# A change to a kernel

A Trainium2 kernel in raw Bass. Each change is traced through the code before it is run; then its result is given, and at the end why.

## The inputs

From the reference program:

~~~python
D_MODEL = 1024
BATCH = 1
SEQ = 512
DEPTH = 2
GRID_W = 64
N_HEADS = 16
N_KV_HEADS = 4
HEAD_DIM = D_MODEL // N_HEADS
GROUP = N_HEADS // N_KV_HEADS
Q_BLOCK = 128
ROPE_THETA = 10000.0
ATTN_QKV = N_HEADS * HEAD_DIM + 2 * N_KV_HEADS * HEAD_DIM
GLA_HEADS = 4
GLA_DK = D_MODEL // 2 // GLA_HEADS
GLA_DV = D_MODEL // GLA_HEADS
GLA_QK = GLA_HEADS * GLA_DK
GLA_V = GLA_HEADS * GLA_DV
GATE_RANK = 16
GATE_TAU = 16.0
GLA_CHUNK = 64
GLA_IN = 2 * GLA_QK + 2 * GLA_V + 2 * GATE_RANK
D_FF = 4 * D_MODEL
N_MIXERS = 2
N_ATTN = (DEPTH + 1) // 2
N_GLA = DEPTH // 2
EPS = 1e-6
DEPTH_2 = 1
CHUNK = 64
HEAD_DIM_2 = 64
A_HEADS = 4
A_LEFT_CHUNKS = 8
A_MAX_REL = 128
B_HEADS = 4
C_HEADS = 4
IDX_HEADS = 4
IDX_DIM = 64
TOPK_MAX = 256
N_BRANCH = 3
MIX_W = 256
D_FF_2 = 2816
CONV_W = 3
NEG = -1e30
N_IN = sum(COL_SIZES)
_drawn_inputs = setup_inputs
def setup_inputs(seed=0):
    out = dict(first_inputs(seed))
    for name, value in second_inputs(seed + 1).items():
        if name != "x":
            out[name + "_2"] = value
    return out
def setup_inputs(seed=0):
    import zlib
    import numpy as np
    out = dict(_drawn_inputs(seed))
    spreads = {}
    factors = {'attn_q_norm': 5.477,
     'attn_k_norm': 5.869,
     'b_ada_2': 2.711,
     'b_gate_2': 27.701,
     'rel_table_2': 4.588,
     'conv_b_2': 8.0,
     'gla_b_gate': 2.755}
    for name, (base, spread) in spreads.items():
        noise = np.random.default_rng([zlib.crc32(name.encode()), seed]).standard_normal(out[name].shape)
        drawn = base * np.exp(spread * noise) if base else spread * noise
        out[name] = __import__('jax').numpy.asarray(drawn.astype(out[name].dtype))
    for name, factor in factors.items():
        out[name] = (out[name] * factor).astype(out[name].dtype)
    return out
~~~

## The kernel

This version passes the check below. Parts that the changes do not touch are left out, as marked.

~~~python
from contextlib import ExitStack
import numpy as np
import concourse.bass as bass
import concourse.mybir as mybir
F32 = mybir.dt.float32
F32R = mybir.dt.float32r
ALU = mybir.AluOpType
ACT = mybir.ActivationFunctionType
AX = mybir.AxisListType.X
P = 128
S = 512
D = 1024
KT = D // P
TT = S // P
# ... lines 15 to 55 left out
def build(nc, xT_d, wb_d, ada_d, prm_d, con_d, rope_d, gup_d, rel_d, sel_d, out_d, upto=99):
    with ExitStack() as ctx:
# ... lines 58 to 173 left out
        def next_hi(act, b, slot):
            if not (isinstance(b, int) and b >= N_BLOCKS):
                split_hi(act, b, slot)
        def next_lo(dve, b, slot):
            if not (isinstance(b, int) and b >= N_BLOCKS):
                split_lo(dve, b, slot)
# ... lines 180 to 283 left out
        def act_proj(act, i, b0, n, src, bank):
            for j in range(4):
                b = b0 + j
                next_hi(act, b + 2, b % 2)
                act.wait_ge(proj_ev, 4 * i + j + 1)
                act_square(act, n, j, src)
        def dve_proj(dve, i, b0, dst, add):
            for j in range(4):
# ... lines 292 to 298 left out
                next_lo(dve, b + 2, b % 2)
        class Attention:
            def __init__(self, name, heads, causal, wide, nmax, total, rinv, ph, pl, th, tl):
# ... lines 302 to 304 left out
                self.S, self.top, self.exp, self.ri, self.hi, self.lo, self.T, self.th_c, self.tl_c, self.PV, self.oh, self.ol = (
# ... lines 306 to 308 left out
        def pe_attend(pe, A, u0, u1, operands, values_of, first, second=None, third=None, fill=None):
            def scores(u):
                head, qt = divmod(u, TT)
                if u == u0:
                    first()
                if u >= 2:
                    pe.wait_ge(A.exp if not A.causal else A.top, u - 1)
# ... lines 316 to 329 left out
            def values(u):
                head, c = divmod(u, TT)
                if u == u0 and third is not None:
# ... lines 333 to 350 left out
            for s in range(u0, u1 + lag):
                if s < u1:
                    scores(s)
                if s == u0 + 1 and second is not None:
                    second()
                if u0 <= s - 3 < u1:
# ... lines 357 to 359 left out
                if u0 <= s - lag < u1:
                    values(s - lag)
        def act_attend(act, A, u0, u1, source, dst, beside=None):
            def probs(u):
                act.wait_ge(A.top, u + 1)
                if u >= 3 and not A.causal:
                    act.wait_ge(A.lo, u - 2)
                n = A.tiles(u) * P
                act.activation(p_s[:, u % 3, 0:n], source(u), ACT.Exp, bias=A.nmax[:, u:u + 1],
                               accum_out=A.total[:, u:u + 1]).then_inc(A.exp, 1)
            def hi(u):
                act.wait_ge(A.ri, u + 1)
                if u >= 2:
                    act.wait_ge(A.T, u - 1)
                n = A.tiles(u) * P
                act.activation(A.ph[:, u % 2, 0:n], p_s[:, u % 3, 0:n], ACT.Copy, scale=A.rinv[:, u:u + 1]).then_inc(A.hi, 1)
            def turned(u):
                act.wait_ge(A.T, u + 1)
                head, qt = divmod(u, TT)
                n = A.tiles(u)
                if A.wide:
                    if qt == 0 and head >= 2:
                        act.wait_ge(A.PV, TT * (head - 1))
                    act.activation(A.th[:, head % 2, :, qt * P:(qt + 1) * P], ps[:, 2 + u % 2, :].rearrange("p (c q) -> p c q", q=P).bitcast(F32), ACT.Copy).then_inc(A.th_c, 1)
                else:
                    if u >= 2:
                        act.wait_ge(A.PV, u - 1)
                    act.activation(A.th[:, u % 2, 0:n * P], ps[:, 2 + u % 2, 0:n * P], ACT.Copy).then_inc(A.th_c, 1)
            def out(head):
                r = slice(64 * (head % 2), 64 * (head % 2) + 64)
                act.wait_ge(A.PV, TT * (head + 1))
                act.activation(dst(head)[0][r], ps[r, head % 2, :], ACT.Copy).then_inc(A.oh, 1)
            lag = 9 if A.wide else 6
            for s in range(u0, u1 + lag):
                if s < u1:
                    probs(s)
                if u0 <= s - 1 < u1:
                    hi(s - 1)
                if u0 <= s - 4 < u1:
                    turned(s - 4)
                if u0 <= s - lag < u1 and (s - lag) % TT == TT - 1:
                    out((s - lag) // TT)
                if beside is not None:
                    beside(s)
        def dve_attend(dve, A, u0, u1, top, dst, beside=None):
            def rinv(u):
                dve.wait_ge(A.exp, u + 1)
                dve.reciprocal(A.rinv[:, u:u + 1], A.total[:, u:u + 1]).then_inc(A.ri, 1)
            def lo(u):
                dve.wait_ge(A.hi, u + 1)
                dve.wait_ge(A.ri, u + 1)
                if u >= 2:
                    dve.wait_ge(A.T, u - 1)
                n = A.tiles(u) * P
                dve.scalar_tensor_tensor(out=A.pl[:, u % 2, 0:n], in0=p_s[:, u % 3, 0:n], scalar=A.rinv[:, u:u + 1],
                                         in1=A.ph[:, u % 2, 0:n].bitcast(F32), op0=ALU.mult, op1=ALU.subtract).then_inc(A.lo, 1)
            def turned(u):
                dve.wait_ge(A.T, u + 1)
                head, qt = divmod(u, TT)
                n = A.tiles(u)
                if A.wide:
                    if qt == 0 and head >= 2:
                        dve.wait_ge(A.PV, TT * (head - 1))
                    dve.tensor_copy(A.tl[:, head % 2, :, qt * P:(qt + 1) * P], ps[:, 4 + u % 2, :].rearrange("p (c q) -> p c q", q=P)).then_inc(A.tl_c, 1)
                else:
                    if u >= 2:
                        dve.wait_ge(A.PV, u - 1)
                    dve.tensor_copy(A.tl[:, u % 2, 0:n * P], ps[:, 4 + u % 2, 0:n * P]).then_inc(A.tl_c, 1)
            def out(head):
                r = slice(64 * (head % 2), 64 * (head % 2) + 64)
                dve.wait_ge(A.oh, head + 1)
                hi, low = dst(head)
                dve.tensor_tensor(low[r], ps[r, head % 2, :], hi[r].bitcast(F32), ALU.subtract).then_inc(A.ol, 1)
            lag = 9 if A.wide else 6
            for s in range(u0, u1 + lag):
                if s < u1:
                    top(s)
                if u0 <= s - 1 < u1:
                    rinv(s - 1)
                if u0 <= s - 2 < u1:
                    lo(s - 2)
                if u0 <= s - 4 < u1:
                    turned(s - 4)
                if u0 <= s - lag < u1 and (s - lag) % TT == TT - 1:
                    out((s - lag) // TT)
                if beside is not None:
                    beside(s)
# ... lines 447 to 481 left out
        def attn_act(act):
# ... lines 483 to 494 left out
            for j in range(N_QKV):
# ... lines 496 to 507 left out
                next_hi(act, b + 2, b % 2)
# ... lines 509 to 511 left out
            act_attend(act, A1, 0, A1.n, lambda u: ps[:, 6 + u % 2, :], lambda h: (h_hi[:, h // 2], h_lo[:, h // 2]))
        def attn_dve(dve):
# ... lines 514 to 535 left out
            for j in range(N_QKV):
# ... lines 537 to 541 left out
                next_lo(dve, b + 2, b % 2)
                for i in AUX_AFTER.get(j, []):
                    rope(i)
            def top(u):
                dve.wait_ge(A1.S, u + 1)
                dve.tensor_reduce(A1.nmax[:, u:u + 1], ps[:, 6 + u % 2, :], AX, ALU.max, negate=True).then_inc(A1.top, 1)
            dve_attend(dve, A1, 0, A1.n, top, lambda h: (h_hi[:, h // 2], h_lo[:, h // 2]))
# ... lines 549 to 554 left out
        def mlp_out(pe, i, u, par, b, slot, after=None):
# ... lines 556 to 568 left out
        def mlp_pe(pe, i, b0, n, after_norm=None):
# ... lines 570 to 597 left out
        def mlp_act(act, i, b0, n):
# ... lines 599 to 610 left out
            next_hi(act, b0 + 2 * u + 3, (b0 + 1) % 2)
# ... lines 612 to 638 left out
        def mlp_dve(dve, i, b0):
# ... lines 640 to 650 left out
            next_lo(dve, b0 + 2 * u + 3, (b0 + 1) % 2)
# ... lines 652 to 733 left out
        def gla_act(act, b0):
# ... lines 735 to 752 left out
            for j in range(N_GLA):
# ... lines 754 to 766 left out
                next_hi(act, b + 2, b % 2)
# ... lines 768 to 793 left out
        def gla_dve(dve, b0):
# ... lines 795 to 816 left out
            for j in range(N_GLA):
                b = b0 + j
                next_lo(dve, b + 2, b % 2)
# ... lines 820 to 930 left out
        X = Attention("x", 12, True, False, mx["x_nmax"], mx["x_sum"], mx["x_rinv"], mx["x_ph"], mx["x_pl"], mx["x_th"], mx["x_tl"])
# ... lines 932 to 950 left out
        def x_dst(head):
            t = (head % 4) // 2 + 2 * (head // 4)
            return mx["x_yhi"][:, t], mx["x_ylo"][:, t]
        def mix_pe(pe, b0):
            def rotate(a):
                pe.wait_ge(x_raw, a + 1)
                if a >= 1:
                    pe.wait_ge(x_rot, a)
                for i in range(2):
                    last = pe.matmul(ps[:, 4 + i, :], mat(ROT_B), mx["x_g"][:, i * S:(i + 1) * S], start=True, stop=True)
                last.then_inc(x_aux, 1)
            def blk(j):
                b, pair = b0 + j, X_PAIR.get(j, j % 2)
                if 2 <= j < 5:
                    pe.wait_ge(x_raw, j - 1)
                elif j == 7:
                    pe.wait_ge(X.top, 4 * TT)
                elif j == 9:
                    pe.wait_ge(X.ol, 4)
                elif j >= 5:
                    pe.wait_ge(x_ev, j - 4)
                if j == 3:
                    pe_token_block(pe, b, b % 2, 1, width=136, count=False)
                    for k in range(KT):
                        last = three(pe, ps[:, 6, :], wtile(b % 2, k * 256 + P), (h_hi[:, k, :], h_lo[:, k, :]), k == 0, k == KT - 1)
                    last.then_inc(block_done, 1)
                elif j in (6, 9):
                    pe_token_block(pe, b, b % 2, pair)
                else:
                    pe_block(pe, b, b % 2, HH, pair, rows=40 if j == 0 else None)
            def negatives():
                pe.wait_ge(sel_in, 16)
                pe.wait_ge(f_row, 1)
                for h in range(4):
                    pe.matmul(ps[:, 4 + h, :], con[0:4, RESET + h * P:RESET + (h + 1) * P], CUM, start=True, stop=True).then_inc(f_pe, 1)
            blk(0)
            blk(1)
            rotate(0)
            blk(2)
            rotate(1)
            blk(3)
            rotate(2)
            pe.wait_ge(x_rot, 3)
            pe.wait_ge(f_raw, 1)
            for i, (qt, h) in enumerate(SCORES):
                if i >= 4:
                    pe.wait_ge(i_relu, i - 3)
                r = slice(64 * (h % 2), 64 * (h % 2) + 64)
                pe.matmul(ps[:, 4 + i % 4, 0:(qt + 1) * P], mx["x_qi"][r, h // 2, qt * P:(qt + 1) * P], mx["x_ki"][r, 0, 0:(qt + 1) * P],
                          start=True, stop=True).then_inc(i_S, 1)
            blk(4)
            blk(5)
            pe.wait_ge(i_relu, len(SCORES))
            pe_attend(pe, X, 0, 4 * TT, x_operands, x_values, first=lambda: pe.wait_ge(x_ev, 3), second=lambda: blk(6),
                      third=lambda: pe.wait_ge(x_ev, 4), fill=lambda: blk(7))
            pe.wait_ge(X.ol, 4)
            pe.wait_ge(x_ev, 5)
            negatives()
            blk(8)
            pe.wait_ge(x_ready, 2)
            pe.wait_ge(f_neg, 4)
            pe_attend(pe, X, 4 * TT, 12 * TT, x_operands, x_values, first=lambda: pe.wait_ge(x_ev, 6), second=lambda: blk(9),
                      third=lambda: pe.wait_ge(x_ev, 7))
        def mix_act(act, b0):
            def tokens(i, n0, n1):
                return pair_(i).rearrange("p a (b n) -> p (a b) n", n=256)[:, :, n0:n1]
            def take(j):
                b = b0 + j
                act.wait_ge(block_done, b + 1)
                if j < 3:
                    if j >= 1:
                        act.wait_ge(x_rot, j)
                    act.activation(two(mx["x_g"][:]), pair_(X_PAIR.get(j, j % 2)), ACT.Copy).then_inc(x_raw, 1)
                elif j == 3:
                    act.activation(mx["c_vh"][:], tokens(1, 0, P), ACT.Copy)
                    act.activation(mx["c_wi"][:], tokens(1, 132, 136), ACT.Copy, scale=0.5).then_inc(x_hi, 1)
                    act.activation(F_LOG, ps[0:4, 6, :], ACT.Identity, bias=pc("b_forget")[0:4]).then_inc(f_raw, 1)
                    act.wait_ge(f_raw, 1)
                    alink(act, act.activation(CUM, F_LOG, ACT.Abs))
                    alink(act, act.activation(CUM, CUM, ACT.Exp, scale=-1.0))
                    act.activation(CUM, CUM, ACT.Ln, bias=1.0).then_inc(f_soft, 1)
                elif j in (6, 9):
                    act.activation(mx["b_vh"][:], tokens(X_PAIR.get(j, j % 2), 0, 256), ACT.Copy).then_inc(x_hi, 1)
                else:
# ... lines 1035 to 1041 stand in the diff
                    act.activation(mx["c_kh"][:] if a == 0 else mx["c_qh"][:],
                                   two(mx["x_rot"][:])[:, 0:1 if a == 0 else 2, :], ACT.Copy).then_inc(x_chi, 1)
                if j == 3:
                    for i, (qt, h) in enumerate(SCORES):
                        act.wait_ge(i_S, i + 1)
                        if i >= 3:
                            act.wait_ge(i_acc, i - 2)
                        n = (qt + 1) * P
                        act.activation(trow[:, i % 3, 0:n], ps[:, 4 + i % 4, 0:n], ACT.Relu, scale=HD ** -0.5).then_inc(i_relu, 1)
                if j == 7:
# ... lines 1052 to 1064 stand in the diff
            def rope(a):
                dve.wait_ge(x_aux, a + 1)
                if a == 0:
                    dve.wait_ge(rope2_in, 32)
                if a == 2:
                    dve.wait_ge(x_ready, 1)
                for i in range(2):
                    g = mx["x_g"][:, i * S:(i + 1) * S]
                    dve.tensor_tensor(g, g, mx["x_cos"][:], ALU.mult)
                    ins = dve.tensor_tensor(mx["x_rot"][:, i * S:(i + 1) * S], ps[:, 4 + i, :], mx["x_sin"][:], ALU.mult)
                link(dve, ins)
                dst = mx["x_qi"][:] if a == 1 else two(mx["x_rot"][:])
                dve.tensor_tensor(dst, two(mx["x_rot"][:]), two(mx["x_g"][:]), ALU.add).then_inc(x_rot, 1)
                dve.wait_ge(x_rot, a + 1)
                if a != 1:
                    if a == 0:
                        link(dve, dve.tensor_copy(mx["x_ki"][:, 0, :], mx["x_rot"][:, S:2 * S]))
                    dve.wait_ge(x_chi, 1 if a == 0 else 2)
                    hi, lo, n = (mx["c_kh"], mx["c_kl"], 1) if a == 0 else (mx["c_qh"], mx["c_ql"], 2)
                    dve.tensor_tensor(lo[:], two(mx["x_rot"][:])[:, 0:n, :], hi[:].bitcast(F32), ALU.subtract).then_inc(x_ready, 1)
                    dve.wait_ge(x_ready, 1 if a == 0 else 2)
            def index_scores():
                for i, (qt, h) in enumerate(SCORES):
                    n = (qt + 1) * P
                    sc = mask_of(qt)
                    w = mx["c_wi"][:, qt, h:h + 1]
                    dve.wait_ge(i_relu, i + 1)
                    if h == 0:
                        dve.tensor_scalar(sc, trow[:, i % 3, 0:n], w, None, ALU.mult).then_inc(i_acc, 1)
                    else:
                        dve.scalar_tensor_tensor(out=sc, in0=trow[:, i % 3, 0:n], scalar=w, in1=sc, op0=ALU.mult, op1=ALU.add).then_inc(i_acc, 1)
                    dve.wait_ge(i_acc, i + 1)
                    if h == 3:
                        link(dve, dve.tensor_tensor(sc[:, n - P:n], sc[:, n - P:n], mat(ADMIT), ALU.add))
            def top_k(r0, r1):
                for r in range(r0, r1):
                    at = [0, 0]
                    for i, qt in enumerate(TURNS[r]):
                        dve.max(mx["x_m8"][:, 8 * i:8 * i + 8], mask_of(qt)).then_inc(chain, 1)
                        links["d"] += 1
                        at[i] = links["d"]
                    for i, qt in enumerate(TURNS[r]):
                        dve.wait_ge(chain, at[i])
                        dve.match_replace(mask_of(qt), mx["x_m8"][:, 8 * i:8 * i + 8], mask_of(qt), TAKEN).then_inc(chain, 1)
                        links["d"] += 1
                    dve.wait_ge(chain, links["d"])
                    for qt in TURNS[r]:
                        if sum(turn.count(qt) for turn in TURNS[:r + 1]) == TOPK // 8:
                            link(dve, dve.tensor_scalar(mask_of(qt), mask_of(qt), TAKEN, NEG, ALU.not_equal, ALU.mult))
            def top(u):
                head, qt = divmod(u, TT)
                h, n = head % 4, X.tiles(u) * P
                s_, sc = ps[:, 6 + u % 2, 0:n], p_s[:, u % 3, 0:n]
                dve.wait_ge(X.S, u + 1)
                if u >= 3:
                    dve.wait_ge(X.lo, u - 2)
                scaled = lambda lo, hi, add: dve.scalar_tensor_tensor(out=sc[:, lo:hi], in0=s_[:, lo:hi], scalar=HD ** -0.5, in1=add,
                                                                      op0=ALU.mult, op1=ALU.add)
                if head >= 8:
                    ins = scaled(0, n, mat(ADMIT) if qt == 0 else mask_of(qt))
                elif head < 4:
                    if qt == 0:
                        ins = scaled(0, n, mx["x_bias"][:, h, P:2 * P])
                    else:
                        ins = scaled(n - 2 * P, n, mx["x_bias"][:, h, :])
                        if n > 2 * P:
                            ins = dve.tensor_scalar(sc[:, 0:n - 2 * P], s_[:, 0:n - 2 * P], HD ** -0.5, pc("rel_far", h), ALU.mult, ALU.add)
                else:
                    link(dve, scaled(0, n, mx["x_neg"][:, h, 0:n]))
                    ins = dve.tensor_tensor(sc[:, n - P:n], sc[:, n - P:n], mat(CAUSAL), ALU.add)
                link(dve, ins)
                dve.tensor_reduce(X.nmax[:, u:u + 1], sc, AX, ALU.max, negate=True).then_inc(X.top, 1)
            def take(j):
                b = b0 + j
                if j < 3:
                    pass
                elif j == 3:
                    dve.wait_ge(x_hi, 1)
                    dve.tensor_tensor(mx["c_vl"][:], tokens(1, 0, P), mx["c_vh"][:].bitcast(F32), ALU.subtract).then_inc(x_ev, 1)
                else:
                    dve.wait_ge(x_hi, j - 2)
                    if j in (6, 9):
                        dve.tensor_tensor(mx["b_vl"][:], tokens(X_PAIR.get(j, j % 2), 0, 256), mx["b_vh"][:].bitcast(F32), ALU.subtract).then_inc(x_ev, 1)
                    else:
                        k = "b_k" if j in (4, 7) else "b_q"
# ... lines 1150 to 1156 stand in the diff
                    link(dve, dve.scalar_tensor_tensor(out=f, in0=f, scalar=0.0, in1=CUM, op0=ALU.min, op1=ALU.subtract))
                    for t in range(TT):
                        w = slice(t * P, (t + 1) * P)
                        ins = dve.tensor_tensor_scan(CUM[:, w], ones[0:4, :], f[:, w], 0.0 if t == 0 else CUM[:, t * P - 1:t * P], ALU.mult, ALU.add)
                        if t < TT - 1:
                            link(dve, ins)
                    ins.then_inc(f_row, 1)
# ... lines 1164 to 1186 stand in the diff
            for p in range(4):
                for br in range(3):
                    b, i = b0 + 4 * p + br, 6 * p + br
                    if i >= 2:
                        if br < 2:
                            pe.wait_ge(t_use, 3 * p - 1 + br)
                        else:
                            pe.wait_ge(t_sig, 3 * p + 1)
                    pe_block(pe, b, b % 2, HH, i % 2)
                b = b0 + 4 * p + 3
                pe.wait_ge(split_done, b + 1)
                for br in range(3):
                    i = 6 * p + 3 + br
                    if br < 2:
                        pe.wait_ge(t_sig, 3 * p + 2 + br)
                    else:
                        pe.wait_ge(t_use, 3 * p + 1)
                    for k in range(2):
                        for n in range(2):
                            last = three(pe, ps[:, 2 * (i % 2) + n, :], wtile(b % 2, (2 * br + k) * 256 + n * P),
                                         (mx["x_yhi"][:, 2 * br + k, :], mx["x_ylo"][:, 2 * br + k, :]), k == 0, k == 1)
                    last.then_inc(t_br if br < 2 else block_done, 1)
        t_br = sem("t_branch")
        def merge_act(act, b0):
            for p in range(4):
                for br in range(3):
                    b = b0 + 4 * p + br
                    act.wait_ge(block_done, b + 1)
                    if p >= 1:
                        act.wait_ge(t_sum, p)
                    for n in range(2):
                        ins = act.activation(mx["x_gate"][:, br, n * S:(n + 1) * S], ps[:, 2 * (br % 2) + n, :], ACT.Sigmoid,
                                             bias=pc("b_gate", 8 * br + 2 * p + n))
                    ins.then_inc(t_sig, 1)
                    next_hi(act, b + 2, b % 2)
                act.wait_ge(t_sum, p + 1)
                act.activation(mx["x_mhi"][:, 2 * p:2 * p + 2, :], two(mx["x_m"][:, p % 2]), ACT.Copy).then_inc(t_hi, 1)
                next_hi(act, b0 + 4 * p + 5, (b0 + 1) % 2)
        def merge_dve(dve, b0):
            for p in range(4):
                for br in range(3):
                    next_lo(dve, b0 + 4 * p + br + 2, (b0 + br) % 2)
                m = mx["x_m"][:, p % 2]
                for br in range(3):
                    if br < 2:
                        dve.wait_ge(t_br, 2 * p + br + 1)
                    else:
                        dve.wait_ge(block_done, b0 + 4 * p + 4)
                    dve.wait_ge(t_sig, 3 * p + br + 1)
                    if br == 0 and p >= 2:
                        dve.wait_ge(t_lo, p - 1)
                        dve.wait_ge(t_hi, p - 1)
                    g = mx["x_gate"][:, br]
                    out = m if br == 0 else g
                    dve.tensor_tensor(two(out), two(g), pair_((br + 1) % 2), ALU.mult).then_inc(t_use, 1)
                    dve.wait_ge(t_use, 3 * p + br + 1)
                    if br >= 1:
                        ins = dve.tensor_tensor(m, m, g, ALU.add)
                        if br == 1:
                            link(dve, ins)
                ins.then_inc(t_sum, 1)
                dve.wait_ge(t_hi, p + 1)
                dve.tensor_tensor(mx["x_mlo"][:, 2 * p:2 * p + 2, :], two(m), mx["x_mhi"][:, 2 * p:2 * p + 2, :].bitcast(F32),
                                  ALU.subtract).then_inc(t_lo, 1)
                next_lo(dve, b0 + 4 * p + 5, (b0 + 1) % 2)
        f_pr, f_ce, f_t1, f_conv, f_ge, f_gm, f_hs, f_ls, f_out, f_add, y_zero = map(sem, (
            "f_params", "f_current", "f_tap1", "f_conv", "f_gelu", "f_gated", "f_h_hi", "f_h_lo", "f_out", "f_added", "y_zero"))
        def ffn_up(pe, u, b, slot, rows=None):
            for which, pair in ((0, 0), (1, 1)):
                if not (isinstance(u, int) and u == 0):
                    pe.wait_ge((f_conv, f_gm)[which], u)
                pe_block(pe, b + which, (slot + which) % 2, HH, pair, rows=rows if which == 0 else None)
        def ffn_down(pe, u, b, slot, after=None):
            pe.wait_ge(f_ls, u + 1)
            pe.wait_ge(split_done, b + 1)
            for q in range(4):
                if not (isinstance(u, int) and u == 0 and q < 2):
                    pe.wait_ge(f_add, u * 4 + (q - 1))
                for k in range(2):
                    for n in range(2):
# ... lines 1267 to 1662 left out
~~~

## The check

Each version is built for the chip and then run in the instruction-level simulator with its race detector on. The run must end, and the outputs must be finite and agree with the reference within bounds. A version can fail by a data race, a semaphore race, a deadlock, NaN or inf, wrong values, a read of memory that it has not written, or a refusal by the build. The simulator fills memory that was never written with NaN and refuses most reads of bytes that still belong to an earlier tile.

## Change 1, to the kernel above

~~~diff
--- before.py
+++ after.py
@@ -1035,7 +1035,8 @@
                     if j == 4:
                         act.wait_ge(x_ready, 2)
                     act.activation(mx["b_kh" if j in (4, 7) else "b_qh"][:], pair_(X_PAIR.get(j, j % 2)), ACT.Copy).then_inc(x_hi, 1)
-                next_hi(act, b + 2, b % 2)
+                if j not in (6, 9):
+                    next_hi(act, b + 2, b % 2)
                 if j in (1, 3):
                     a = 0 if j == 1 else 2
                     act.wait_ge(x_rot, a + 1)
@@ -1052,13 +1053,19 @@
                     for h in range(4):
                         act.wait_ge(f_pe, h + 1)
                         act.activation(mx["x_neg"][:, h, :], ps[:, 4 + h, :], ACT.Copy, scale=-1.0).then_inc(f_neg, 1)
+            def beside(s):
+                for u0, j in ((0, 6), (4 * TT, 9)):
+                    if s == u0 + 1:
+                        take(j)
+                    if s == u0 + 3:
+                        next_hi(act, b0 + j + 2, (b0 + j) % 2)
             source = lambda u: p_s[:, u % 3, 0:X.tiles(u) * P]
             for j in range(6):
                 take(j)
-            act_attend(act, X, 0, 4 * TT, source, x_dst, lambda s: take(6) if s == 1 else None)
+            act_attend(act, X, 0, 4 * TT, source, x_dst, beside)
             take(7)
             take(8)
-            act_attend(act, X, 4 * TT, 12 * TT, source, x_dst, lambda s: take(9) if s == 4 * TT + 1 else None)
+            act_attend(act, X, 4 * TT, 12 * TT, source, x_dst, beside)
         def mix_dve(dve, b0):
             def tokens(i, n0, n1):
                 return pair_(i).rearrange("p a (b n) -> p (a b) n", n=256)[:, :, n0:n1]
@@ -1150,7 +1157,8 @@
                         dve.tensor_tensor(mx[k + "l"][:], pair_(X_PAIR.get(j, j % 2)), mx[k + "h"][:].bitcast(F32), ALU.subtract).then_inc(x_ev, 1)
                 if j in (1, 2, 3):
                     rope(j - 1)
-                next_lo(dve, b + 2, b % 2)
+                if j not in (6, 9):
+                    next_lo(dve, b + 2, b % 2)
                 if j == 3:
                     dve.wait_ge(f_soft, 1)
                     f = F_LOG
@@ -1164,23 +1172,28 @@
                     index_scores()
                 if j in ROUNDS:
                     top_k(*ROUNDS[j])
-            ROUNDS = {3: (0, 4), 4: (4, 7), 5: (7, 10), 6: (10, 12), 7: (14, 17), 8: (17, 21), 9: (21, 24)}
-            BESIDE = {4 * TT + 2: (12, 13), 4 * TT + 3: (13, 14)}
-            def beside_a(s):
-                if s == 1:
-                    take(6)
-                if s in BESIDE:
-                    top_k(*BESIDE[s])
+            ROUNDS = {3: (0, 4), 4: (4, 7), 5: (7, 10), 7: (14, 17), 8: (17, 19)}
+            BESIDE = {4 * TT + i: (10 + i, 11 + i) for i in range(4)}
+            BESIDE_B = {4 * TT + 5 + 2 * i: (19 + i, 20 + i) for i in range(5)}
+            def beside(u0, j, turns):
+                def work(s):
+                    if s == u0 + 1:
+                        take(j)
+                    if s == u0 + 3:
+                        next_lo(dve, b0 + j + 2, (b0 + j) % 2)
+                    if s in turns:
+                        top_k(*turns[s])
+                return work
             for j in range(6):
                 take(j)
             dve.wait_ge(bias_in, 16)
             for h in range(4):
                 ins = dve.tensor_tensor(mx["x_bias"][:, h, P:2 * P], mx["x_bias"][:, h, P:2 * P], mat(ADMIT), ALU.add)
             link(dve, ins)
-            dve_attend(dve, X, 0, 4 * TT, top, x_dst, beside_a)
+            dve_attend(dve, X, 0, 4 * TT, top, x_dst, beside(0, 6, BESIDE))
             take(7)
             take(8)
-            dve_attend(dve, X, 4 * TT, 12 * TT, top, x_dst, lambda s: take(9) if s == 4 * TT + 1 else None)
+            dve_attend(dve, X, 4 * TT, 12 * TT, top, x_dst, beside(4 * TT, 9, BESIDE_B))
         t_sig, t_use, t_sum, t_hi, t_lo = map(sem, ("t_gate", "t_used", "t_merged", "t_hi", "t_lo"))
         def merge_pe(pe, b0):
             pe.wait_ge(X.ol, 12)
~~~

### Trace

1. The diff, hunk by hunk.
 - ACT `take`: `next_hi` is skipped for j = 6 and 9 (weight-split slots).
 - ACT `beside(s)`: a new function calls `take(6)`/`take(9)` at `u0 + 1` and `next_hi` at `u0 + 3`. The same function object goes to both `act_attend` calls. It touches `block_done`, `x_hi`, `mx["b_vh"]` and the split slots.
 - DVE `take`: `next_lo` is skipped for j = 6 and 9.
 - DVE `ROUNDS`, `BESIDE`, `BESIDE_B`, `beside(u0, j, turns)`: the top-k rounds move. They touch `x_m8`, `mask_of(qt)` and `chain`.
 - The two `dve_attend` calls each receive their own closure.

2. Loop ranges. `X = Attention("x", 12, True, False, ...)` matches `(name, heads, causal, wide, ...)`, so `causal` is True and `wide` is False. Hence `lag = 9 if A.wide else 6` gives 6. The loop is `for s in range(u0, u1 + lag)` and TT = 512 // 128 = 4. The first call, 0 to 16, runs s = 0..21. The second, 16 to 48, runs s = 16..53. The two ranges overlap on s = 16..21.

3. Deferred `next_hi`/`next_lo`. Does skipping them lose a split? In the first attention, s = 3 issues block `b0 + 8` into slot `(b0 + 6) % 2`, the arguments the old `take(6)` gave. `take(7)` later issues `b0 + 9`, so split order stays 8 then 9. PE needs block 7 at its `fill`, and that split came from `take(5)`. Block 8 is needed only after the first attention. On DVE the same positions hold. No split is lost on this path.

4. Top-k rounds on DVE. Is each round run once and in order?
 - `ROUNDS` covers 0-4, 4-7 and 7-10 at j = 3, 4, 5.
 - `BESIDE` gives s = 16, 17, 18, 19 rounds 10, 11, 12, 13, all within the first range ending at 21.
 - `take(7)` runs 14-17 and `take(8)` runs 17-19.
 - `BESIDE_B` gives s = 21, 23, 25, 27, 29 rounds 19 to 23.
 - `top(u)` first reads `mask_of` for `head >= 8`, which is u = 32 at s = 32, after round 23 at s = 29.
 All 24 rounds land once, before use. `chain` is incremented and waited on by DVE alone in these lines, with `links["d"]` advanced in program order. The placement of `x_m8` is in lines left out, so its possible sharing cannot be settled here.

5. DVE closures. Can the first attention fire the second one's entries, given the overlap of s = 16..21? `beside(0, 6, BESIDE)` tests `s == 1`, `s == 3` and its own `turns`. At s = 17 it runs only `top_k(11, 12)`. The closure `beside(4 * TT, 9, BESIDE_B)` is handed only to the second call. DVE is separated per call.

6. ACT closure. Is ACT separated as well? Its body is `for u0, j in ((0, 6), (4 * TT, 9)):` with `if s == u0 + 1: take(j)`. Here `u0` is the tuple's value and not the attention's argument, and both pairs are tested on every call. First attention:
 - s = 0: nothing.
 - s = 1: `take(6)`, as intended.
 - s = 3: `next_hi(act, b0 + 8, ...)`.
 - s = 16: nothing.
 - s = 17: the second pair matches, 17 == 16 + 1, so `take(9)` is emitted inside the first attention.
 - s = 19: `next_hi(act, b0 + 11, ...)` is emitted too.
 In the second attention s = 17 matches once more and emits `take(9)` again. The removed text had `take(9)` only in the lambda of the second call, so nothing kept it out of the first except that separation.

7. What the early `take(9)` waits on. Its first line is `act.wait_ge(block_done, b + 1)` with `b = b0 + 9`, so `block_done >= b0 + 10`. Blocks are counted in order by PE: `blk(6)` and `blk(7)` are issued as `second` and `fill` of the first `pe_attend`; `blk(8)` comes after `pe.wait_ge(X.ol, 4)`; `blk(9)` is `second` of the second `pe_attend`. So at most b0 + 8 is reached before PE passes `X.ol >= 4`.

8. Can `X.ol` reach 4 with ACT held at s = 17? `X.ol` is incremented by DVE's `out(head)`, which first waits `dve.wait_ge(A.oh, head + 1)`. Its fourth increment needs `A.oh >= 4`, which comes from ACT's `out(3)`. ACT emits that at s - 6 = 15, i.e. s = 21. The Trainium skill's PSUM page states that the ScalarE queue is strict FIFO, so instructions behind the blocked wait do not run ahead of it. In addition ACT's `turned(14)` and `turned(15)`, emitted at s = 18 and 19, also sit behind it, so the last units' `A.th_c` never rises and `A.PV` cannot reach 16.

9. The cycle. ACT at s = 17 waits for block 9 from PE. PE waits on `X.ol >= 4` (or earlier, on the missing converted tile). DVE waits on `A.oh >= 4`. ACT's `out(3)` sits behind ACT's own wait. Could another increment of `block_done` release it? The `block_done` increments visible in `mix_pe` are one per block in PE program order, and later users such as `merge_pe` start behind `pe.wait_ge(X.ol, 12)`. Nothing closes the cycle.

10. The duplicate `take(9)`. It would raise `x_hi` an extra time and write `b_vh` at the wrong moment, but the first copy never gets past its opening wait, so these are not reached.

11. Weighing. The split deferral and DVE schedule trace as consistent where visible. The ACT function's fire at s = 17 in the first attention depends on no timing: the range 0..21 always contains 17. The forecast is a hang on every schedule, with ACT, PE and DVE waiting on one another, before any wrong value could reach an output.

Verdict before the run: it deadlocks (chance of passing: 2 in 100).

### Result

The version deadlocked.

~~~text
DeadlockException: Deadlock detected!
simulate(): machine quiescent with 18 timeline(s) still parked — deadlock:
  core 0 I-11917: parked on SemWait { wait: SyncWait { sync_type: semaphore, id: 193, ant_name: Some("x_t_hi"), wait_mode: sem_ge_imm, wait_value: Some(15), wait_reg: None }, receive_overhead_ns: 12 }
  core 0 I-14624: parked on SemWait { wait: SyncWait { sync_type: semaphore, id: 96, ant_name: Some("barrier_Pool_Activation_PE_DVE_SP_gather"), wait_mode: sem_ge_imm, wait_value: Some(4), wait_reg: None }, receive_overhead_ns: 8 }
  core 0 I-14640: parked on SemWait { wait: SyncWait { sync_type: semaphore, id: 114, ant_name: Some("split_done"), wait_mode: sem_ge_reg, wait_value: None, wait_reg: Some("SP_tmp_190") }, receive_overhead_ns: 0 }
  core 0 I-2663: parked on SemWait { wait: SyncWait { sync_type: semaphore, id: 115, ant_name: Some("block_done"), wait_mode: sem_ge_imm, wait_value: Some(101), wait_reg: None }, receive_overhead_ns: 8 }
  core 0 I-5367: parked on SemWait { wait: SyncWait { sync_type: semaphore, id: 196, ant_name: Some("x_o_hi"), wait_mode: sem_ge_imm, wait_value: Some(4), wait_reg: None }, receive_overhead_ns: 7 }
[cut]
~~~

## Trying a fix

Step 6 found it: ACT's shared `beside` emits `take(9)` inside the first attention. The `block_done` wait for 101 fits its `b0 + 10`, likely with `b0` 91; `x_t_hi` at 15 is likely PE needing `turned(14)`, and `x_o_hi` at 4 is DVE's `out(3)`. The list is cut. The pair must be bound per call.

~~~diff
--- before.py
+++ after.py
@@ -1054,17 +1054,18 @@
                         act.wait_ge(f_pe, h + 1)
                         act.activation(mx["x_neg"][:, h, :], ps[:, 4 + h, :], ACT.Copy, scale=-1.0).then_inc(f_neg, 1)
-            def beside(s):
-                for u0, j in ((0, 6), (4 * TT, 9)):
+            def beside(u0, j):
+                def work(s):
                     if s == u0 + 1:
                         take(j)
                     if s == u0 + 3:
                         next_hi(act, b0 + j + 2, (b0 + j) % 2)
+                return work
             source = lambda u: p_s[:, u % 3, 0:X.tiles(u) * P]
             for j in range(6):
                 take(j)
-            act_attend(act, X, 0, 4 * TT, source, x_dst, beside)
+            act_attend(act, X, 0, 4 * TT, source, x_dst, beside(0, 6))
             take(7)
             take(8)
-            act_attend(act, X, 4 * TT, 12 * TT, source, x_dst, beside)
+            act_attend(act, X, 4 * TT, 12 * TT, source, x_dst, beside(4 * TT, 9))
         def mix_dve(dve, b0):
             def tokens(i, n0, n1):
~~~

The first ACT attention now emits only `take(6)` and the split of `b0 + 8`, so s = 17 no longer waits for block 9, and `turned(14)` and `out(3)` follow. `take(9)` comes once, in the second attention, in step with DVE. The split order stays 8, 9, 10, 11 on both engines. What remains is risk the hang hid: the longer use of `x_m8` and the masks, whose placement is in left-out lines, and the later split of each block. Chance of passing: 88 in 100.

The patched version passed the check.

The run confirms that one pair per call ends the deadlock; the patched version was not run on a chip. The patch cures the fault, adds no wait and gives up nothing of the change. The forecast's "the later split of each block" is too wide: only the splits of `b0 + 8` and `b0 + 11` move later. `x_m8` and the masks passed in the simulator. DVE's closures already bind per call and need no mending.

## Why change 1 failed

What decides the case is wait order on one engine. A wait must not stand ahead of the work on which its own satisfaction depends, and the Trainium skill's PSUM page gives ScalarE a strict FIFO queue, so later ACT work cannot pass it. Before the change, a separate lambda for each call kept `take(9)` out of the first attention. A chip would hang too, since the waits are unsatisfiable in program order.

The trace in hindsight. Step 6 decided it, with steps 7 and 8 giving the counts. Step 11 is false in "with ACT, PE and DVE waiting on one another": the cycle is very likely ACT and PE, with PE held on the converted tile. DVE, parked on `x_o_hi`, is a bystander whose `turned(14)` and `turned(15)` were already emitted ahead of that wait. Step 9 named "PE waits on `X.ol >= 4`" first; its bracket, the missing converted tile, is very likely the true place. Its one increment per block rested on the left-out bodies of `pe_block` and `pe_token_block`, and its closing "Nothing closes the cycle" should say that nothing breaks it.

Step 4 is off by one in saying that `top(u)` first reads `mask_of` at u = 32: there qt is 0 and the line reads `mat(ADMIT)`, so the first such read is u = 33, still after round 23. The pass of the patched version settles the doubt about `x_m8` in step 4 for the simulator only.

To carry over. When one callback replaces separate ones for loops whose index ranges overlap through a pipeline lag (here 0 to 21 and 16 to 53), check that each trigger fires only in its own loop, and whether a wait it emits early depends on work queued behind it.
